# A change to a kernel

A Trainium2 kernel in raw Bass. Each change is traced through the code before it is run; then its result is given, and at the end why.

## The inputs

From the reference program:

~~~python
D_MODEL = 1024
BATCH = 1
SEQ = 256
DEPTH = 1
HEAD_DIM = 64
N_Q_HEADS = 8
N_KV_HEADS = 2
Q_PER_KV = N_Q_HEADS // N_KV_HEADS
ATTN_WIDTH = N_Q_HEADS * HEAD_DIM
KV_WIDTH = N_KV_HEADS * HEAD_DIM
WINDOW = 128
ATT_BLOCK = 128
CHUNK = 128
N_SG_GROUPS = 8
SG_GROUP_DIM = 64
SG_WIDTH = N_SG_GROUPS * SG_GROUP_DIM
SPLIT_SIZES = (ATTN_WIDTH, KV_WIDTH, KV_WIDTH, SG_WIDTH, SG_WIDTH, D_MODEL, D_MODEL)
IN_WIDTH = sum(SPLIT_SIZES)
SPLIT_POINTS = tuple(int(v) for v in np.cumsum(SPLIT_SIZES)[:-1])
N_EXPERTS = 32
TOP_K = 4
D_EXPERT = D_MODEL
SWIGLU_LIMIT = 7.0
SWIGLU_ALPHA = 1.702
MOE_BLOCK = 256
NORM_EPS = 1e-6
kernel_name = 'hybrid_gmlp_swa_sink_moe_block'
_drawn_inputs = setup_inputs
def setup_inputs(seed: int = 0) -> dict:
    key = jax.random.key(seed)
    ks = jax.random.split(key, 28)
    L, D, E, I = DEPTH, D_MODEL, N_EXPERTS, D_EXPERT
    nrm = lambda k, shape, s: jax.random.normal(k, shape, jnp.float32) * s
    gain = lambda k, shape: 1.0 + 0.05 * jax.random.normal(k, shape, jnp.float32)
    return {
        'x': nrm(ks[0], (BATCH, SEQ, D), 1.0),
        'c': nrm(ks[1], (BATCH, D), 1.0),
        'w_mod': nrm(ks[2], (L, D, 6 * D), D ** -0.5),
        'b_mod': nrm(ks[3], (L, 6 * D), 0.02),
        'g_pre_mix': gain(ks[4], (L, D)),
        'g_post_mix': gain(ks[5], (L, D)),
        'w_in': nrm(ks[6], (L, D, IN_WIDTH), D ** -0.5),
        'b_in': nrm(ks[7], (L, IN_WIDTH), 0.02),
        'attn_sinks': nrm(ks[8], (L, N_Q_HEADS), 0.5),
        'sg_ln_g': gain(ks[9], (L, SG_WIDTH)),
        'sg_ln_b': nrm(ks[10], (L, SG_WIDTH), 0.02),
        'sg_w': nrm(ks[11], (L, N_SG_GROUPS, CHUNK, CHUNK), CHUNK ** -0.5),
        'sg_b': gain(ks[12], (L, N_SG_GROUPS, CHUNK)),
        'w_br_attn': nrm(ks[13], (L, ATTN_WIDTH, D), ATTN_WIDTH ** -0.5),
        'w_br_sg': nrm(ks[14], (L, SG_WIDTH, D), SG_WIDTH ** -0.5),
        'w_out': nrm(ks[15], (L, D, D), D ** -0.5),
        'b_out': nrm(ks[16], (L, D), 0.02),
        'g_pre_ffn': gain(ks[17], (L, D)),
        'g_post_ffn': gain(ks[18], (L, D)),
        'w_router': nrm(ks[19], (L, D, E), D ** -0.5),
        'b_router': nrm(ks[20], (L, E), 0.01),
        'w_mlp1': nrm(ks[21], (L, E, D, 2 * I), D ** -0.5),
        'b_mlp1': nrm(ks[22], (L, E, 2 * I), 0.02),
        'w_mlp2': nrm(ks[23], (L, E, I, D), I ** -0.5),
        'b_mlp2': nrm(ks[24], (L, E, D), 0.02),
    }
def setup_inputs(seed=0):
    import zlib
    import numpy as np
    out = dict(_drawn_inputs(seed))
    spreads = {}
    factors = {'b_mlp1': 5.979, 'b_mlp2': 8.0}
    for name, (base, spread) in spreads.items():
        noise = np.random.default_rng([zlib.crc32(name.encode()), seed]).standard_normal(out[name].shape)
        drawn = base * np.exp(spread * noise) if base else spread * noise
        out[name] = __import__('jax').numpy.asarray(drawn.astype(out[name].dtype))
    for name, factor in factors.items():
        out[name] = (out[name] * factor).astype(out[name].dtype)
    return out
~~~

## The kernel

This version passes the check below. Parts that the changes do not touch are left out, as marked.

~~~python
from contextlib import ExitStack
import numpy as np
import concourse.bass as bass
import concourse.mybir as mybir
F32 = mybir.dt.float32
I32 = mybir.dt.int32
ACT = mybir.ActivationFunctionType
ALU = mybir.AluOpType
AX = mybir.AxisListType
P = 128
SEQ, D = 256, 1024
TT = SEQ // P
KT = D // P
HEADS, KV_HEADS, HD = 8, 2, 64
GROUPS, SGW = 8, 512
EXPERTS, TOP_K = 32, 4
BLK = 32
MAX_BLOCKS = SEQ // BLK
HALF = 512
NQ, QW = 4, D // 4
QUARTER = 32
ALPHA, LIMIT, EPS = 1.702, 7.0, 1e-6
SLOTS, PIECE = 6, KT * D
FRONT_SLOTS = 3
FAR = 1.0e30
MASKED = -1.0e30
UNROUTED = 10000.0
MOD_EARLY, IN_PIECES, MOD_LATE = [0, 1], [2, 3, 4, 5], [6, 7, 8, 9]
BR_PIECE, OUT_PIECE, FRONT_PIECES = 10, 11, 12
V_C, V_GPREMIX, V_BQ, V_BK, V_BU, V_BG, V_ROWS = 0, 8, 16, 20, 21, 25, 41
def layer_program(nc, t, out):
    ctx = ExitStack()
    with ctx:
        def sb(name, shape, dt=F32):
            return ctx.enter_context(nc.sbuf_tensor(name, shape, dt))
        def sem(name):
            return ctx.enter_context(nc.semaphore(name))
        W = sb("weight_slots", [P, SLOTS, KT, D])
        h2 = sb("h2", [P, TT, D])
        ident = sb("ident", [P, P])
        slot_iota = sb("slot_iota", [P, SEQ])
# ... lines 42 to 44 left out
        order = sb("order", [P, EXPERTS], I32)
        nblk = sb("nblk", [P, EXPERTS], I32)
# ... lines 47 to 52 left out
        mod_late = sb("mod_late", [P, 2, HALF])
        post_rows = sb("post_rows", [P, 2, HALF])
# ... lines 55 to 63 left out
        def fb(*dims):
            n = int(np.prod(dims))
            a = front[:, place[0]:place[0] + n]
            place[0] += n
            assert place[0] <= FRONT_SLOTS * PIECE, place[0]
            names = [f"d{i}" for i in range(len(dims))]
            return a if len(dims) == 1 else a.rearrange(
                f"p ({' '.join(names)}) -> p {' '.join(names)}",
                **{n: d for n, d in zip(names, dims)})
# ... lines 73 to 106 left out
        def fcols(n):
            fs[0] += n
            assert fs[0] <= 320
            return f_small[:, fs[0] - n:fs[0]]
# ... lines 111 to 115 left out
        sink8 = fcols(HEADS)
# ... lines 117 to 123 left out
        sm = [0]
        def scols(*dims):
            n = int(np.prod(dims))
            sm[0] += n
            assert sm[0] <= 456
            a = small[:, sm[0] - n:sm[0]]
            return a if len(dims) == 1 else a.rearrange("p (a b) -> p a b", a=dims[0])
        bias_router = scols(EXPERTS)
        revidx = scols(EXPERTS)
        padded = scols(TT, EXPERTS + TOP_K)
        largest = scols(TT, 2 * TOP_K)
        chosen = scols(TT, EXPERTS)
        negtop, gsum = scols(TT), scols(TT)
        blocks_f, ends = scols(EXPERTS), scols(MAX_BLOCKS - 1)
        warm = scols(1)
        key, place_f, flip = scols(EXPERTS - 2), scols(EXPERTS - 2), scols(EXPERTS - 2)
        sumsq_f, rstd_f = scols(TT), scols(TT)
        banks = ctx.enter_context(nc.psum_tensor("banks", [P, 8, 512], F32))
        big = banks[:, 4:8, :]
        bigf = big.rearrange("p b n -> p (b n)")
        mod_ps = banks[:, 3, :]
        bank_g, bank_l, bank_y, bank_x = (banks[:, b, 0:QW] for b in range(4))
        turned_g = bank_g
        y_ps = bigf.rearrange("p (t n) -> p t n", t=TT)
        sums = big.rearrange("p q (t n) -> p q t n", t=TT)
        park = nc.dram_tensor("parked", (P, (TT + 1) * D), F32).ap()
# ... lines 150 to 154 left out
        x_in, vecs_in, bmod_in, sgw_in, cols_in = map(sem, (
            "x_in", "vecs_in", "bmod_in", "sgw_in", "cols_in"))
# ... lines 157 to 163 left out
        mod_full, mod_ready = sem("mod_full"), sem("mod_ready")
        mod_evac, modT_full, late_in, lgT_full, lgT_ready = map(sem, (
            "mod_evac", "modT_full", "late_in", "lgT_full", "lgT_ready"))
        hT_dve, hT_act = sem("hT_dve"), sem("hT_act")
        z_full, z_evac = sem("z_full"), sem("z_evac")
# ... lines 169 to 176 left out
        mod_rows_ready, rowb_full, rowb_evac = map(sem, (
            "mod_rows_ready", "rowb_full", "rowb_evac"))
# ... lines 179 to 188 left out
        table_ready, front_done, parked = sem("table_ready"), sem("front_done"), sem("parked")
# ... lines 190 to 199 left out
        def piece(w):
            return w.rearrange("(k p) n -> p k n", p=P)
# ... lines 202 to 205 left out
        w2 = t["w_mlp2"].rearrange("l e (k p) n -> (l e) p k n", p=P)
        x_dram = t["x"].rearrange("b (t p) n -> p (b t) n", p=P)
        out_dram = out.rearrange("b (t p) n -> p (b t) n", p=P)
        IN_W = t["w_in"].shape[2]
        x1_back = W[:, 0, 0:TT, :]
        row_back = W[:, 0, TT, :]
        y_out = W[:, 1, 0:TT, :]
        fsq_scratch = W[:, 1, TT:2 * TT, :]
        sq_scratch = hT.rearrange("p k s -> p (k s)").rearrange("p (t n) -> p t n", t=TT)
        piece_done = [(mod_full, 1), (mod_full, 2), (z_full, 11), (z_full, 17), (z_full, 25),
                      (z_full, 31), (mod_full, 3), (mod_full, 4), (mod_full, 5), (mod_full, 6),
                      (br_full, KT), (y_full, 2 * TT)]
        block = ctx.enter_context(nc.Block())
        @block.sync
        def _(sp):
            for n in range(FRONT_PIECES):
                s = n % FRONT_SLOTS
                if n >= FRONT_SLOTS:
                    sp.wait_ge(*piece_done[n - FRONT_SLOTS])
                if n == 1:
                    sp.wait_ge(early_issued, 1)
                if n in MOD_EARLY:
                    sp.dma_start(W[:, s], w_mod[:, :, n * D:(n + 1) * D]).then_inc(slot_full[s], 16)
                elif n == IN_PIECES[0]:
                    for h in range(2):
                        sp.dma_start(W[:, s, :, h * HALF:(h + 1) * HALF],
                                     w_in[:, :, h * HALF:(h + 1) * HALF]
                                     ).then_inc((slot_full[s], in_rest_full)[h], 16)
                    sp.sem_inc(rest_may_go, 1)
                elif n in IN_PIECES:
                    a = (n - IN_PIECES[0]) * D
                    b = min(a + D, IN_W)
                    sp.dma_start(W[:, s, :, 0:b - a], w_in[:, :, a:b]).then_inc(slot_full[s], 16)
                elif n in MOD_LATE:
                    a = (n - MOD_LATE[0] + 2) * D
                    sp.dma_start(W[:, s], w_mod[:, :, a:a + D]).then_inc(slot_full[s], 16)
                elif n == BR_PIECE:
                    sp.dma_start(W[:, s, 0:4], w_br_attn).then_inc(slot_full[s], 16)
                    sp.dma_start(W[:, s, 4:8], w_br_sg).then_inc(br_sg_full, 16)
                else:
                    sp.dma_start(W[:, s], w_out).then_inc(slot_full[s], 16)
            def load(e, half, value):
                s = 3 * half
                sp.wait_ge(g_full, value)
                sp.dma_start(W[:, s], w1[e, :, :, 0:D]).then_inc(slot_full[s], 16)
                sp.wait_ge(l_full, value)
                sp.dma_start(W[:, s + 1], w1[e, :, :, D:2 * D]).then_inc(slot_full[s + 1], 16)
                sp.wait_ge(res_full, value)
                sp.dma_start(W[:, s + 2], w2[e]).then_inc(slot_full[s + 2], 16)
            sp.wait_ge(*piece_done[FRONT_PIECES - 3])
            sp.dma_start(W[:, 0], w1[0, :, :, 0:D]).then_inc(slot_full[0], 16)
            sp.wait_ge(*piece_done[FRONT_PIECES - 2])
            sp.dma_start(W[:, 1], w1[0, :, :, D:2 * D]).then_inc(slot_full[1], 16)
            sp.wait_ge(merged_ready, KT)
            sp.dma_start(W[:, 3], w1[1, :, :, 0:D]).then_inc(slot_full[3], 16)
            sp.wait_ge(*piece_done[FRONT_PIECES - 1])
            sp.dma_start(W[:, 2], w2[0]).then_inc(slot_full[2], 16)
            sp.wait_ge(x1_ready, TT)
# ... lines 264 to 291 left out
        def _(pool):
# ... lines 293 to 315 left out
            for done in (sel_ready, gsel_ready, bsel_ready):
                pool.sem_inc(done, 1)
            pool.wait_ge(table_ready, 1)
            pool.wait_ge(gates_ready, 1)
            blk = pool.alloc_register("pool_block")
            pool.reg_mov(blk, 1)
            def turns(first, end):
                with pool.Fori(first, end) as i:
# ... lines 324 to 326 left out
                    with pool.Fori(0, n) as c:
# ... lines 328 to 330 left out
                        pool.wait_ge(gsel_ready, prev)
                        pool.sem_inc(pool_waits, 1)
                        for m in range(TT):
                            last = g.tensor_tensor(
# ... lines 335 to 337 left out
                        pool.wait_ge(distance_ready, prev)
                        pool.sem_inc(pool_waits, 1)
                        g.tensor_scalar(sel[:], sel[:], 0.0, None, ALU.is_equal).then_inc(sel_ready, 1)
                        pool.wait_ge(gm_full, prev)
                        pool.wait_ge(sel_ready, this)
                        pool.sem_inc(pool_waits, 1)
                        for m in range(TT):
                            last = g.tensor_tensor(
# ... lines 346 to 349 left out
                        pool.wait_ge(l_full, prev)
                        pool.sem_inc(pool_waits, 1)
                        g.tensor_copy(bsel[:], ident[:, bass.ds(4 * e, 4)].unsqueeze(2)
                                      .to_broadcast([P, 4, BLK])).then_inc(bsel_ready, 1)
                        pool.reg_add(blk, blk, 1)
            turns(0, 2)
# ... lines 356 to 359 left out
            pool.wait_ge(gsel_ready, total)
            pool.sem_inc(pool_waits, 1)
            g.memset(sel[:], 0.0).then_inc(sel_ready, 1)
        @block.scalar
        def _(act):
            s = nc.scalar
            def spread_vector(dst, src, done):
                act.dma_start(dst, src.rearrange("(q n) -> q n", n=QW).unsqueeze(1).to_broadcast(
                    [NQ, QUARTER, QW])).then_inc(done, 16)
            b_in = t["b_in"]
            vec_loads = [
# ... lines 371 to 377 left out
                act.dma_start(x_sb[:, m, :], x_dram[:, m, :]).then_inc(x_in, 16)
            b_mod = t["b_mod"][0]
            for i in range(2):
                spread_vector(mod_early[:, i * QW:(i + 1) * QW], b_mod[i * D:(i + 1) * D], bmod_in)
            act.dma_start(sg_rows, t["sg_w"].rearrange("l g t s -> t (l g) s")).then_inc(sgw_in, 16)
            act.sem_inc(early_issued, 1)
            act.wait_ge(rest_may_go, 1)
            for dst, src in ((bias_v, b_in[:, 640:768]), (bias_vsg, b_in[:, 1280:1792]),
                             (ln_g, t["sg_ln_g"]), (ln_b, t["sg_ln_b"]), (bias_out, t["b_out"]),
                             (bias_router, t["b_router"]), (sink8, t["attn_sinks"])):
                act.dma_start(dst, src.to_broadcast([P, src.shape[1]])).then_inc(cols_in, 16)
            for half in range(2):
                act.dma_start(sg_bias[half * HD:(half + 1) * HD],
                              t["sg_b"].rearrange("l (j h) t -> (l h) j t", h=2)[half:half + 1]
                              .to_broadcast([HD, 4, P])).then_inc(cols_in, 16)
            act.dma_start(wr, t["w_router"][0].rearrange("(k p) e -> p k e", p=P)).then_inc(cols_in, 16)
            act.dma_start(b2_sb, t["b_mlp2"][0]).then_inc(cols_in, 16)
            act.dma_start(b1q[:], t["b_mlp1"].rearrange("l e (n c) -> (l e n) c", c=HALF)
                          ).then_inc(cols_in, 16)
            for i in range(4):
                spread_vector(mod_late[:, i // 2, (i % 2) * QW:(i % 2 + 1) * QW],
# ... lines 399 to 402 left out
            act.wait_ge(warm_ready, 1)
            act.wait_ge(z_full, 1)
            s.copy(vecT[:, 0:V_ROWS], banks[:, 0, 0:V_ROWS]).then_inc(z_evac, 1)
            act.wait_ge(z_evac, 1)
# ... lines 407 to 411 left out
            def root(n, dst):
                act.wait_ge(root_in, n + 1)
                s.activation(dst, dst, ACT.Sqrt).then_inc(root_out, 1)
            root(0, rstd)
            act.wait_ge(modT_full, 1)
            for i in range(2):
                last = s.copy(modT[:, KT * i:KT * (i + 1)].rearrange("p (q j) -> p j q", j=2),
                              mod_ps[:, QW * i:QW * (i + 1)].rearrange(
                                  "p (j q n) -> p j q n", j=2, q=NQ)[:, :, :, 0])
            last.then_inc(mod_ready, 1)
            act.wait_ge(xnT_full, 1)
            act.wait_ge(mod_ready, 2)
            for k in range(KT // 2, KT):
                last = s.activation(hT[:, k, :], bigf[:, k * SEQ:(k + 1) * SEQ], ACT.Identity,
                                    bias=modT[:, k:k + 1], scale=A1[:, k:k + 1])
            last.then_inc(hT_act, 1)
            for half in range(2):
                act.wait_ge(z_full, 2 + half)
                s.copy(wT[:, 4 * half:4 * half + 4, :],
                       banks[:, 1 + half, :].rearrange("p (g t) -> p g t", g=4)
                       ).then_inc(z_evac, 1)
            def z_tile(r, dst, width, func, bias):
                act.wait_ge(z_full, r + 1)
                src = banks[:, r % 3, 0:width]
                if bias is None:
                    s.copy(dst, src).then_inc(z_evac, 1)
                else:
                    s.activation(dst, src, func, bias=bias).then_inc(z_evac, 1)
            def gate_tile(j):
                z_tile(15 + j, gate_sig[:, j, :], SEQ, ACT.Sigmoid, vecT[:, V_BG + j:V_BG + j + 1])
            def exps(b, L):
                act.wait_ge(negm_ready, 2 * b + 1)
                for h in range(HEADS):
                    last = s.activation(L[:, h, :], L[:, h, :], ACT.Exp, scale=0.125,
                                        bias=negm[:, b, h:h + 1], accum_out=den[:, b, h:h + 1])
                last.then_inc(probs_exp, 1)
                act.wait_ge(negm_ready, 2 * b + 2)
                s.activation(sinkp[:, b, :], sinkp[:, b, :], ACT.Exp).then_inc(sink_exp, 1)
# ... lines 450 to 477 left out
            for i in range(2):
                act.wait_ge(rowb_full, i + 1)
                act.wait_ge(ysg_ready, 1)
                for j, r in enumerate(((0, 2), (1, 3))[i]):
                    s.copy(rows[:, r, :].rearrange("p (q n) -> p q n", q=NQ),
                           big[:, :, j * QW:(j + 1) * QW]).then_inc(rowb_evac, 1)
            for m in range(TT):
                act.wait_ge(y_biased, 2 * m + 2)
# ... lines 486 to 504 left out
            for done in (xg_evac, xgT_ready, sig_ready, actT_ready):
                act.sem_inc(done, 1)
            act.wait_ge(table_ready, 1)
            blk = act.alloc_register("act_block")
            act.reg_mov(blk, 1)
            def gathered(count, read):
                act.wait_ge(gather_full, count)
                act.wait_ge(xturn_full, read)
                s.copy(xg_rows, bank_x).then_inc(xg_evac, 1)
                act.wait_ge(xturn_full, count)
                act.wait_ge(l_full, read)
                s.copy(xgT, bank_y).then_inc(xgT_ready, 1)
# ... lines 517 to 551 left out
        def _(dve):
            v = nc.vector
            steps = [0]
            def link(ins):
                steps[0] += 1
                ins.then_inc(dve_step, 1)
                dve.wait_ge(dve_step, steps[0])
            roots = [0]
            def rstd_of(dst, sq, n):
                link(v.tensor_scalar(dst, sq, 1.0 / n, EPS, ALU.mult, ALU.add))
                v.reciprocal(dst, dst).then_inc(root_in, 1)
                roots[0] += 1
                dve.wait_ge(root_out, roots[0])
# ... lines 565 to 570 left out
            for m in range(TT):
                v.tensor_scalar(xn[:, m, :], x_sb[:, m, :], rstd[:, m:m + 1], None,
                                ALU.mult).then_inc(xn_ready, 1)
            dve.wait_ge(mod_full, 2)
            dve.wait_ge(bmod_in, 16 * 2)
            v.tensor_tensor(mod_early, mod_early, mod_ps, ALU.add).then_inc(mod_evac, 1)
            dve.wait_ge(mod_ready, 1)
            v.scalar_tensor_tensor(out=A1, in0=modT[:, 8:16], scalar=1.0,
                                   in1=vecT[:, V_GPREMIX:V_GPREMIX + KT],
                                   op0=ALU.add, op1=ALU.mult).then_inc(mod_ready, 1)
            dve.wait_ge(mod_ready, 2)
            dve.wait_ge(xnT_full, 1)
            for k in range(KT // 2):
                last = v.tensor_scalar(hT[:, k, :], bigf[:, k * SEQ:(k + 1) * SEQ], A1[:, k:k + 1],
                                       modT[:, k:k + 1], ALU.mult, ALU.add)
            last.then_inc(hT_dve, 1)
            dve.wait_ge(cols_in, 16 * 12)
            link(v.tensor_scalar(sink8, sink8, 8.0, None, ALU.mult))
            dve.wait_ge(z_evac, 9)
            v.tensor_tensor(v_tok, v_tok, bias_v.unsqueeze(1).to_broadcast([P, TT, P]),
                            ALU.add).then_inc(v_ready, 1)
            def logits(b, L, src, dist_b):
                dve.wait_ge(scores_full, b + 1)
                for h in range(HEADS):
                    slope = 2.0 ** (-8.0 * (h + 1) / HEADS)
                    last = v.scalar_tensor_tensor(out=L[:, h, :], in0=dist_b, scalar=-8.0 * slope,
                                                  in1=src[:, (h % 2) * 4 + h // 2, :], op0=ALU.mult, op1=ALU.add)
                last.then_inc(logits_ready, 1)
                dve.wait_ge(logits_ready, b + 1)
                link(v.tensor_reduce(mx[:, b, :], L, AX.X, ALU.max))
                link(v.tensor_tensor(mx[:, b, :], mx[:, b, :], sink8, ALU.max))
                v.tensor_scalar(negm[:, b, :], mx[:, b, :], -0.125, None,
                                ALU.mult).then_inc(negm_ready, 1)
                dve.wait_ge(negm_ready, 2 * b + 1)
                v.scalar_tensor_tensor(out=sinkp[:, b, :], in0=sink8, scalar=0.125,
                                       in1=negm[:, b, :], op0=ALU.mult,
                                       op1=ALU.add).then_inc(negm_ready, 1)
            def probs(b, L, width):
                dve.wait_ge(probs_exp, b + 1)
                dve.wait_ge(sink_exp, b + 1)
                link(v.tensor_tensor(den[:, b, :], den[:, b, :], sinkp[:, b, :], ALU.add))
                link(v.reciprocal(den[:, b, :], den[:, b, :]))
                v.tensor_tensor(L, L, den[:, b, :].unsqueeze(2).to_broadcast([P, HEADS, width]),
                                ALU.mult).then_inc(probs_ready, 1)
            dve.wait_ge(consts_ready, 4)
            v.tensor_scalar(ends, slot_iota[:, 1:MAX_BLOCKS], float(BLK), 0.5, ALU.mult, ALU.add)
            logits(0, L1, bigf.rearrange("p (h k) -> p h k", h=HEADS), dist)
            dve.wait_ge(z_evac, 15)
            for m in range(TT):
                v.tensor_tensor(v_sg[:, m, :], v_sg[:, m, :], bias_vsg,
                                ALU.add).then_inc(vsg_biased, 1)
            logits(1, L0, bigf[:, 0:1024].rearrange("p (h k) -> p h k", h=HEADS), dist[:, P:2 * P])
            for m in range(TT):
                dve.wait_ge(vsg_gelu, m + 1)
                link(v.bn_stats(stats[:, m, :], v_sg[:, m, :]))
                link(v.bn_aggr(mv[:, m, :], stats[:, m, :]))
            rstd_of(ln_rstd, mv[:, :, 1], 1)
            for m in range(TT):
                link(v.tensor_scalar(v_sg[:, m, :], v_sg[:, m, :], mv[:, m, 0:1],
                                     ln_rstd[:, m:m + 1], ALU.subtract, ALU.mult))
                link(v.tensor_tensor(v_sg[:, m, :], v_sg[:, m, :], ln_g, ALU.mult))
                v.tensor_tensor(v_sg[:, m, :], v_sg[:, m, :], ln_b, ALU.add).then_inc(vsg_ready, 1)
            probs(0, L1, 2 * P)
            probs(1, L0, P)
            dve.wait_ge(late_in, 16 * 7)
            dve.wait_ge(mod_full, 4)
            link(v.tensor_tensor(mod_late[:, 0, :], mod_late[:, 0, :], mod_ps, ALU.add))
            dve.sem_inc(mod_evac, 1)
            v.tensor_tensor(mod_late[:, 0, 0:QW], mod_late[:, 0, 0:QW], post_rows[:, 0, 0:QW],
                            ALU.mult).then_inc(mod_rows_ready, 1)
            dve.wait_ge(mix_full, 1)
            link(v.tensor_tensor(
                ysgT.rearrange("p j (b q) -> p j b q", b=2),
                bigf[:, 0:1024].rearrange("p (j b q) -> p j b q", j=4, b=2),
                sg_bias.unsqueeze(2).to_broadcast([P, 4, 2, P]), ALU.add))
            v.tensor_tensor(ysgT, ysgT, uT, ALU.mult).then_inc(ysg_ready, 1)
            dve.wait_ge(mod_full, 6)
            link(v.tensor_tensor(mod_late[:, 1, :], mod_late[:, 1, :], mod_ps, ALU.add))
            v.scalar_tensor_tensor(out=mod_late[:, 1, 0:QW], in0=mod_late[:, 1, 0:QW], scalar=1.0,
                                   in1=post_rows[:, 1, 0:QW], op0=ALU.add, op1=ALU.mult)
            v.tensor_tensor(mod_late[:, 1, QW:2 * QW], mod_late[:, 1, QW:2 * QW],
                            post_rows[:, 1, QW:2 * QW], ALU.mult).then_inc(mod_rows_ready, 1)
            for n in range(KT):
                dve.wait_ge(br_full, n + 1)
                if n:
                    dve.wait_ge(merged_ready, n)
                src = banks[:, n % 3, :]
                v.tensor_tensor(mT[:, n, :], src[:, 0:SEQ], gate_sig[:, n, :],
                                ALU.mult).then_inc(dve_step, 1)
                v.tensor_tensor(branch, src[:, SEQ:2 * SEQ], gate_sig[:, 8 + n, :],
                                ALU.mult).then_inc(dve_step, 1)
# ... lines 662 to 696 left out
            link(last)
            v.tensor_scalar(negtop, largest[:, :, TOP_K], -1.0, None, ALU.mult).then_inc(negtop_ready, 1)
            dve.wait_ge(gexp_ready, 1)
            for m in range(TT):
                last = v.match_replace(padded[:, m, :], largest[:, m, :], padded[:, m, :], MASKED)
            link(last)
            v.tensor_scalar(chosen, lg, MASKED, None, ALU.is_equal).then_inc(chosen_ready, 1)
            dve.wait_ge(chosen_ready, 1)
            v.memset(y_sb, 0.0).then_inc(res_ready, 1)
# ... lines 706 to 716 left out
            full_blocks = post_rows[:].rearrange("p i n -> p (i n)")[:, 0:EXPERTS * (MAX_BLOCKS - 1)
                                                                     ].rearrange("p (e j) -> p e j", e=EXPERTS)
            over = [P, EXPERTS, MAX_BLOCKS - 1]
            link(v.tensor_tensor(full_blocks, pos_ps[:, 2, :].unsqueeze(2).to_broadcast(over),
                                 ends.unsqueeze(1).to_broadcast(over), ALU.is_gt))
            link(v.tensor_reduce(blocks_f, full_blocks, AX.X, ALU.add))
            link(v.tensor_scalar(blocks_f, blocks_f, 1.0, None, ALU.add))
            link(v.scalar_tensor_tensor(out=key, in0=pos_ps[:, 2, 2:EXPERTS], scalar=float(EXPERTS),
                                        in1=revidx[:, 2:EXPERTS], op0=ALU.mult, op1=ALU.add))
            R = EXPERTS - 2
            square = [P, R, R]
            grid = post_rows[:].rearrange("p i n -> p (i n)")[:, 0:R * R].rearrange(
                "p (a b) -> p a b", a=R)
            link(v.tensor_tensor(grid, key.unsqueeze(1).to_broadcast(square),
                                 key.unsqueeze(2).to_broadcast(square), ALU.is_gt))
            link(v.tensor_reduce(place_f, grid, AX.X, ALU.add))
            link(v.tensor_scalar(flip, place_f, -4.0, 2.0 * R - 5.0, ALU.mult, ALU.add))
            link(v.scalar_tensor_tensor(out=flip, in0=place_f, scalar=R / 2 - 1.5, in1=flip,
                                        op0=ALU.is_gt, op1=ALU.mult))
            link(v.scalar_tensor_tensor(out=place_f, in0=place_f, scalar=2.0, in1=flip,
                                        op0=ALU.mult, op1=ALU.add))
            v.tensor_copy(nblk[:, 0:2], blocks_f[:, 0:2])
            v.tensor_copy(order[:, 0:2], slot_iota[:, 0:2]).then_inc(table_ready, 1)
            link(v.tensor_scalar(place_f, place_f, 2.0, 0.0, ALU.add, ALU.max))
            for table, values in ((order, slot_iota[:, 2:EXPERTS]), (nblk, blocks_f[:, 2:EXPERTS])):
                link(v.tensor_tensor(grid, slot_iota[:, 0:R].unsqueeze(2).to_broadcast(square),
                                     place_f.unsqueeze(1).to_broadcast(square), ALU.is_equal))
                link(v.tensor_tensor(grid, grid, values.unsqueeze(1).to_broadcast(square),
                                     ALU.mult))
                link(v.tensor_reduce(key, grid, AX.X, ALU.add))
                link(v.tensor_copy(table[:, 2:EXPERTS], key))
            dve.sem_inc(order_ready, 1)
            for done in (g_ready, l_ready, gl_ready, act_ready):
                dve.sem_inc(done, 1)
            blk = dve.alloc_register("dve_block")
            dve.reg_mov(blk, 1)
            def turns(first, end):
                with dve.Fori(first, end) as i:
                    n = dve.value_load(nblk[0:1, bass.ds(i, 1)], min_val=1, max_val=MAX_BLOCKS)
                    with dve.Fori(0, n) as _c:
                        prev = dve.snap(blk)
                        this = dve.snap(prev + 1)
                        dve.wait_ge(g_full, this)
                        v.tensor_scalar(gbuf, bank_g, LIMIT, None, ALU.min).then_inc(g_ready, 1)
                        dve.wait_ge(l_full, this)
                        dve.wait_ge(act_ready, prev)
                        v.tensor_scalar(lbuf, bank_l, LIMIT, -LIMIT, ALU.min,
                                        ALU.max).then_inc(l_ready, 1)
                        dve.wait_ge(l_ready, this)
                        dve.wait_ge(g_ready, this)
# ... lines 767 to 786 left out
        def _(pe):
            mm, tr = nc.tensor.matmul, nc.tensor.transpose
            def piece_in(n):
                pe.wait_ge(slot_full[n % FRONT_SLOTS], 16 * (n // FRONT_SLOTS + 1))
                return W[:, n % FRONT_SLOTS]
            pe.wait_ge(consts_ready, 1)
            pe.wait_ge(vecs_in, 16 * 6)
            tr(banks[:, 0, 0:V_ROWS], vec_rows[0:V_ROWS, :],
               ident[0:V_ROWS, 0:V_ROWS]).then_inc(z_full, 1)
            def modulation(i, n):
                w = piece_in(n)
                at = (i % 2) * QW
                for k in range(KT):
                    for q in range(NQ):
                        last = mm(mod_ps[q * QUARTER:(q + 1) * QUARTER, at:at + QW],
                                  cact[:, k:k + 1].to_broadcast([P, QUARTER]),
                                  w[:, k, q * QW:(q + 1) * QW], start=(k == 0),
                                  stop=(k == KT - 1))
                last.then_inc(mod_full, 1)
            pe.wait_ge(cact_ready, 1)
            modulation(0, MOD_EARLY[0])
# ... lines 808 to 813 left out
            modulation(1, MOD_EARLY[1])
            pe.wait_ge(mod_evac, 1)
            for j in range(4):
                last = tr(mod_ps[:, j * P:(j + 1) * P], mod_early[:, j * P:(j + 1) * P], ident[:])
            last.then_inc(modT_full, 1)
            pe.wait_ge(sgw_in, 16)
            for half in range(2):
                for g in range(4):
                    last = tr(banks[:, 1 + half, g * P:(g + 1) * P],
                              sg_rows[:, 4 * half + g, :], ident[:])
                last.then_inc(z_full, 1)
            pe.wait_ge(hT_dve, 1)
            pe.wait_ge(hT_act, 1)
            def z_bank(r):
                pe.wait_ge(z_evac, r - 2)
                return banks[:, r % 3, :]
            def z_transposed(r, w, cols):
                b = z_bank(r)
                for k in range(KT):
                    last = mm(b[:, 0:SEQ], w[:, k, cols], hT[:, k, :], start=(k == 0),
                              stop=(k == KT - 1))
                last.then_inc(z_full, 1)
            w = piece_in(IN_PIECES[0])
            for j in range(4):
# ... lines 838 to 841 left out
            for m in range(TT):
                for k in range(KT):
                    last = mm(b[:, m * P:(m + 1) * P], hT[:, k, m * P:(m + 1) * P],
                              w[:, k, 640:768], start=(k == 0), stop=(k == KT - 1))
            last.then_inc(z_full, 1)
            for j in range(2):
                z_transposed(9 + j, w, slice(768 + j * P, 768 + (j + 1) * P))
            def scores(b, width):
                pe.wait_ge(z_evac, 8)
                pe.wait_ge(k_swapped, 1)
                q = slice(P, 2 * P) if b == 0 else slice(0, P)
                for h in range(HEADS):
                    part = slice((h % 2) * HD, (h % 2 + 1) * HD)
                    keys = kT if h % 2 == h // 4 else kT_swapped
                    at = ((h % 2) * 4 + h // 2) * width
                    last = mm(bigf[:, at:at + width], qT[part, h // 2, q],
                              keys[part, 0:width], start=True, stop=True)
                last.then_inc(scores_full, 1)
            scores(0, 2 * P)
            w = piece_in(IN_PIECES[1])
            for j in range(2):
                z_transposed(11 + j, w, slice(j * P, (j + 1) * P))
            for m in range(TT):
                b = z_bank(13 + m)
                for k in range(KT):
                    last = mm(b, hT[:, k, m * P:(m + 1) * P], w[:, k, 256:768], start=(k == 0),
                              stop=(k == KT - 1))
                last.then_inc(z_full, 1)
            for j in range(2):
                z_transposed(15 + j, w, slice(768 + j * P, 768 + (j + 1) * P))
            pe.wait_ge(logits_ready, 1)
            scores(1, P)
            w = piece_in(IN_PIECES[2])
            for j in range(8):
                z_transposed(17 + j, w, slice(j * P, (j + 1) * P))
            w = piece_in(IN_PIECES[3])
            for j in range(6):
                z_transposed(25 + j, w, slice(j * P, (j + 1) * P))
            pe.wait_ge(probs_ready, 2)
            tiles = [L0[:, h, :] for h in range(HEADS)] + [
                L1[:, h, kb * P:(kb + 1) * P] for h in range(HEADS) for kb in range(2)]
            for r in range(3):
                if r == 0:
                    pe.wait_ge(logits_ready, 2)
                if r == 2:
                    pe.wait_ge(pT_evac, 1)
                b = 1024 * (r % 2)
                for i in range(8):
                    last = tr(bigf[:, b + i * P:b + (i + 1) * P], tiles[8 * r + i], ident[:])
                last.then_inc(pT_full, 1)
                if r == 1:
                    pe.wait_ge(mod_ready, 1)
                    modulation(2, MOD_LATE[0])
            modulation(3, MOD_LATE[1])
            pe.wait_ge(v_ready, 1)
            pe.wait_ge(pT_evac, 3)
            for h in range(HEADS):
                vh = slice((h // 4) * HD, (h // 4 + 1) * HD)
                rows_h = slice((h % 2) * HD, (h % 2 + 1) * HD)
                at = 1024 + (h // 2) * SEQ
                mm(bigf[rows_h, at:at + P], v_tok[:, 0, vh], pT[:, h, :], start=True, stop=True)
                for kb in range(2):
                    last = mm(bigf[rows_h, at + P:at + 2 * P], v_tok[:, kb, vh],
                              pT[:, 8 + 2 * h + kb, :], start=(kb == 0), stop=(kb == 1))
            last.then_inc(att_full, 1)
            pe.wait_ge(vsg_ready, TT)
            pe.wait_ge(masked_w, 1)
            for g in range(GROUPS):
                rows_g = slice((g % 2) * HD, (g % 2 + 1) * HD)
                for m in range(TT):
                    at = (g // 2) * SEQ + m * P
                    last = mm(bigf[rows_g, at:at + P], v_sg[:, m, g * HD:(g + 1) * HD], wT[:, g, :],
                              start=True, stop=True)
            last.then_inc(mix_full, 1)
            pe.wait_ge(mod_evac, 2)
            modulation(4, MOD_LATE[2])
            def spread_over_partitions(i):
                pe.wait_ge(mod_rows_ready, i + 1)
                for q in range(NQ):
                    row = slice(q * QUARTER, q * QUARTER + 1)
                    last = mm(big[:, q, :], ones[row, :], mod_late[row, i, :], start=True, stop=True)
                last.then_inc(rowb_full, 1)
            pe.wait_ge(att_evac, 1)
            pe.wait_ge(ysg_ready, 1)
            spread_over_partitions(0)
            modulation(5, MOD_LATE[3])
            w = piece_in(BR_PIECE)
            pe.wait_ge(br_sg_full, 16)
            pe.wait_ge(z_evac, 31)
            for n in range(KT):
                if n >= 3:
                    pe.wait_ge(merged_ready, n - 2)
                if n == 2:
                    pe.wait_ge(rowb_evac, 2)
                    spread_over_partitions(1)
# ... lines 937 to 972 left out
            E = EXPERTS
# ... lines 974 to 984 left out
            def open_sums(quarters):
                for q in quarters:
                    for m in range(TT):
                        last = mm(sums[:, q, m, :], gT[:, m, :], b2_sb[:, q * QW:(q + 1) * QW],
                                  start=(m == 0), stop=False, skip_group_check=True)
                return last
            open_sums((0, 1))
            for done in (xturn_full, gm_full, g_full, l_full, aturn_full, res_full, combined,
                         gather_full):
                pe.sem_inc(done, 1)
            pe.wait_ge(table_ready, 1)
            blk = pe.alloc_register("pe_block")
            pe.reg_mov(blk, 1)
            part = [slice(q * BLK, (q + 1) * BLK) for q in range(NQ)]
            cols = [slice(q * QW, (q + 1) * QW) for q in range(NQ)]
            def gather():
                for m in range(TT):
                    for q in range(NQ):
                        last = mm(bank_x[part[q], :], sel[:, m, :], h2[:, m, cols[q]],
                                  start=(m == 0), stop=(m == TT - 1))
                last.then_inc(gather_full, 1)
            def combine(stop):
                for m in range(TT):
                    for q in range(NQ):
                        last = mm(sums[:, q, m, :], gm[part[q], m, :], y_sb[part[q], :],
                                  start=False, stop=stop, skip_group_check=True)
                last.then_inc(combined, 1)
            def turn(bank, rows_sb, full):
                for j in range(2):
                    last = tr(bank[:, j * P:(j + 1) * P], rows_sb[:, j * P:(j + 1) * P], ident[:])
                last.then_inc(full, 1)
            def layer(bank, w, turned, bias_row, full):
                if bias_row is not None:
                    for q in range(NQ):
                        mm(bank[part[q], :], bsel[:, bias_row + q // 2, :],
                           b1q[:, (q % 2) * QW:(q % 2 + 1) * QW], start=True, stop=False)
                for k in range(KT):
                    at = (k % 2) * P + (k // 2) * BLK
                    for q in range(NQ):
                        last = mm(bank[part[q], :], turned[:, at:at + BLK], w[:, k, cols[q]],
                                  start=(bias_row is None and k == 0), stop=(k == KT - 1))
                last.then_inc(full, 1)
            def expert_block(base, full):
                prev = pe.snap(blk)
                this = pe.snap(prev + 1)
# ... lines 1030 to 1032 left out
                pe.wait_ge(xgT_ready, this)
                pe.wait_ge(slot_full[base], full)
                layer(bank_g, W[:, base], xgT, 0, g_full)
                pe.wait_ge(sel_ready, following)
                gather()
                pe.wait_ge(actT_ready, prev)
                pe.wait_ge(slot_full[base + 1], full)
                layer(bank_l, W[:, base + 1], xgT, 2, l_full)
                pe.wait_ge(res_ready, prev)
# ... lines 1042 to 1053 left out
                pe.wait_ge(xgT_ready, following)
                pe.wait_ge(slot_full[base + 2], full)
                layer(bank_y, W[:, base + 2], actT, None, res_full)
                pe.reg_add(blk, blk, 1)
# ... lines 1058 to 1064 left out
            def turns(i):
                for half in range(2):
                    n = pe.value_load(nblk[0:1, bass.ds(2 * i + half, 1)], min_val=1,
                                      max_val=MAX_BLOCKS)
                    first = FRONT_PIECES // FRONT_SLOTS + 1 if half == 0 else 1
                    full = pe.snap(16 * i + 16 * first)
                    with pe.Fori(0, n) as _c:
                        expert_block(3 * half, full)
# ... lines 1073 to 1080 left out
_INS = ["x", "c", "w_mod", "b_mod", "g_pre_mix", "g_post_mix", "w_in", "b_in", "attn_sinks",
        "sg_ln_g", "sg_ln_b", "sg_w", "sg_b", "w_br_attn", "w_br_sg", "w_out", "b_out",
        "g_pre_ffn", "g_post_ffn", "w_router", "b_router", "w_mlp1", "b_mlp1", "w_mlp2", "b_mlp2"]
def kernel(**inputs):
    import concourse.bacc as bacc
    from concourse.bass_utils import run_bass_kernel_spmd
    nc = bacc.Bacc("TRN2", target_bir_lowering=False, num_devices=1, dynamic_dma_scratch_size=64)
    arrays, t = {}, {}
    for name in _INS:
        a = np.ascontiguousarray(inputs[name])
        arrays[name] = a
        t[name] = nc.dram_tensor(name, a.shape, F32, kind="ExternalInput").ap()
    out = nc.dram_tensor("out", (1, SEQ, D), F32, kind="ExternalOutput").ap()
    layer_program(nc, t, out)
    r = run_bass_kernel_spmd(nc, [arrays], core_ids=[0])
    return r.results[0]["out"]
~~~

## The check

Each version is built for the chip and then run in the instruction-level simulator with its race detector on. The run must end, and the outputs must be finite and agree with the reference within bounds. A version can fail by a data race, a semaphore race, a deadlock, NaN or inf, wrong values, a read of memory that it has not written, or a refusal by the build. The simulator fills memory that was never written with NaN and refuses most reads of bytes that still belong to an earlier tile.

## Change 1, to the kernel above

~~~diff
--- before.py
+++ after.py
@@ -25,9 +25,14 @@
 FAR = 1.0e30
 MASKED = -1.0e30
 UNROUTED = 10000.0
-MOD_EARLY, IN_PIECES, MOD_LATE = [0, 1], [2, 3, 4, 5], [6, 7, 8, 9]
+MOD_EARLY, IN_PIECES, MOD_LATE = [0, 1], [2, 4, 6, 8], [3, 5, 7, 9]
 BR_PIECE, OUT_PIECE, FRONT_PIECES = 10, 11, 12
 V_C, V_GPREMIX, V_BQ, V_BK, V_BU, V_BG, V_ROWS = 0, 8, 16, 20, 21, 25, 41
+RANKS = EXPERTS - 2
+FULL_RANKS = [(7 * k + 6) % (RANKS // 2) for k in range(RANKS // 2)]
+EMPTY_RANKS = list(range(RANKS - 1, RANKS // 2 - 1, -1))
+RANK_OF_TURN = [EMPTY_RANKS[0]] + [r for full, empty in zip(FULL_RANKS, EMPTY_RANKS[1:] + [None])
+                                   for r in (full, empty) if r is not None]
 def layer_program(nc, t, out):
     ctx = ExitStack()
     with ctx:
@@ -136,7 +141,7 @@
         negtop, gsum = scols(TT), scols(TT)
         blocks_f, ends = scols(EXPERTS), scols(MAX_BLOCKS - 1)
         warm = scols(1)
-        key, place_f, flip = scols(EXPERTS - 2), scols(EXPERTS - 2), scols(EXPERTS - 2)
+        key, rank, turn_rank = scols(RANKS), scols(RANKS), scols(RANKS)
         sumsq_f, rstd_f = scols(TT), scols(TT)
         banks = ctx.enter_context(nc.psum_tensor("banks", [P, 8, 512], F32))
         big = banks[:, 4:8, :]
@@ -212,8 +217,8 @@
         y_out = W[:, 1, 0:TT, :]
         fsq_scratch = W[:, 1, TT:2 * TT, :]
         sq_scratch = hT.rearrange("p k s -> p (k s)").rearrange("p (t n) -> p t n", t=TT)
-        piece_done = [(mod_full, 1), (mod_full, 2), (z_full, 11), (z_full, 17), (z_full, 25),
-                      (z_full, 31), (mod_full, 3), (mod_full, 4), (mod_full, 5), (mod_full, 6),
+        piece_done = [(mod_full, 1), (mod_full, 2), (z_full, 11), (mod_full, 3), (z_full, 17),
+                      (mod_full, 4), (z_full, 25), (mod_full, 5), (z_full, 31), (mod_full, 6),
                       (br_full, KT), (y_full, 2 * TT)]
         block = ctx.enter_context(nc.Block())
         @block.sync
@@ -233,11 +238,11 @@
                                      ).then_inc((slot_full[s], in_rest_full)[h], 16)
                     sp.sem_inc(rest_may_go, 1)
                 elif n in IN_PIECES:
-                    a = (n - IN_PIECES[0]) * D
+                    a = IN_PIECES.index(n) * D
                     b = min(a + D, IN_W)
                     sp.dma_start(W[:, s, :, 0:b - a], w_in[:, :, a:b]).then_inc(slot_full[s], 16)
                 elif n in MOD_LATE:
-                    a = (n - MOD_LATE[0] + 2) * D
+                    a = (MOD_LATE.index(n) + 2) * D
                     sp.dma_start(W[:, s], w_mod[:, :, a:a + D]).then_inc(slot_full[s], 16)
                 elif n == BR_PIECE:
                     sp.dma_start(W[:, s, 0:4], w_br_attn).then_inc(slot_full[s], 16)
@@ -384,7 +389,7 @@
             act.wait_ge(rest_may_go, 1)
             for dst, src in ((bias_v, b_in[:, 640:768]), (bias_vsg, b_in[:, 1280:1792]),
                              (ln_g, t["sg_ln_g"]), (ln_b, t["sg_ln_b"]), (bias_out, t["b_out"]),
-                             (bias_router, t["b_router"]), (sink8, t["attn_sinks"])):
+                             (bias_router, t["b_router"]), (turn_rank, t["rank_of_turn"]), (sink8, t["attn_sinks"])):
                 act.dma_start(dst, src.to_broadcast([P, src.shape[1]])).then_inc(cols_in, 16)
             for half in range(2):
                 act.dma_start(sg_bias[half * HD:(half + 1) * HD],
@@ -584,7 +589,7 @@
                 last = v.tensor_scalar(hT[:, k, :], bigf[:, k * SEQ:(k + 1) * SEQ], A1[:, k:k + 1],
                                        modT[:, k:k + 1], ALU.mult, ALU.add)
             last.then_inc(hT_dve, 1)
-            dve.wait_ge(cols_in, 16 * 12)
+            dve.wait_ge(cols_in, 16 * 13)
             link(v.tensor_scalar(sink8, sink8, 8.0, None, ALU.mult))
             dve.wait_ge(z_evac, 9)
             v.tensor_tensor(v_tok, v_tok, bias_v.unsqueeze(1).to_broadcast([P, TT, P]),
@@ -620,6 +625,12 @@
                 v.tensor_tensor(v_sg[:, m, :], v_sg[:, m, :], bias_vsg,
                                 ALU.add).then_inc(vsg_biased, 1)
             logits(1, L0, bigf[:, 0:1024].rearrange("p (h k) -> p h k", h=HEADS), dist[:, P:2 * P])
+            dve.wait_ge(late_in, 16 * 7)
+            dve.wait_ge(mod_full, 4)
+            link(v.tensor_tensor(mod_late[:, 0, :], mod_late[:, 0, :], mod_ps, ALU.add))
+            dve.sem_inc(mod_evac, 1)
+            v.tensor_tensor(mod_late[:, 0, 0:QW], mod_late[:, 0, 0:QW], post_rows[:, 0, 0:QW],
+                            ALU.mult).then_inc(mod_rows_ready, 1)
             for m in range(TT):
                 dve.wait_ge(vsg_gelu, m + 1)
                 link(v.bn_stats(stats[:, m, :], v_sg[:, m, :]))
@@ -632,24 +643,18 @@
                 v.tensor_tensor(v_sg[:, m, :], v_sg[:, m, :], ln_b, ALU.add).then_inc(vsg_ready, 1)
             probs(0, L1, 2 * P)
             probs(1, L0, P)
-            dve.wait_ge(late_in, 16 * 7)
-            dve.wait_ge(mod_full, 4)
-            link(v.tensor_tensor(mod_late[:, 0, :], mod_late[:, 0, :], mod_ps, ALU.add))
-            dve.sem_inc(mod_evac, 1)
-            v.tensor_tensor(mod_late[:, 0, 0:QW], mod_late[:, 0, 0:QW], post_rows[:, 0, 0:QW],
-                            ALU.mult).then_inc(mod_rows_ready, 1)
+            dve.wait_ge(mod_full, 6)
+            link(v.tensor_tensor(mod_late[:, 1, :], mod_late[:, 1, :], mod_ps, ALU.add))
+            v.scalar_tensor_tensor(out=mod_late[:, 1, 0:QW], in0=mod_late[:, 1, 0:QW], scalar=1.0,
+                                   in1=post_rows[:, 1, 0:QW], op0=ALU.add, op1=ALU.mult)
+            v.tensor_tensor(mod_late[:, 1, QW:2 * QW], mod_late[:, 1, QW:2 * QW],
+                            post_rows[:, 1, QW:2 * QW], ALU.mult).then_inc(mod_rows_ready, 1)
             dve.wait_ge(mix_full, 1)
             link(v.tensor_tensor(
                 ysgT.rearrange("p j (b q) -> p j b q", b=2),
                 bigf[:, 0:1024].rearrange("p (j b q) -> p j b q", j=4, b=2),
                 sg_bias.unsqueeze(2).to_broadcast([P, 4, 2, P]), ALU.add))
             v.tensor_tensor(ysgT, ysgT, uT, ALU.mult).then_inc(ysg_ready, 1)
-            dve.wait_ge(mod_full, 6)
-            link(v.tensor_tensor(mod_late[:, 1, :], mod_late[:, 1, :], mod_ps, ALU.add))
-            v.scalar_tensor_tensor(out=mod_late[:, 1, 0:QW], in0=mod_late[:, 1, 0:QW], scalar=1.0,
-                                   in1=post_rows[:, 1, 0:QW], op0=ALU.add, op1=ALU.mult)
-            v.tensor_tensor(mod_late[:, 1, QW:2 * QW], mod_late[:, 1, QW:2 * QW],
-                            post_rows[:, 1, QW:2 * QW], ALU.mult).then_inc(mod_rows_ready, 1)
             for n in range(KT):
                 dve.wait_ge(br_full, n + 1)
                 if n:
@@ -723,24 +728,16 @@
             link(v.tensor_scalar(blocks_f, blocks_f, 1.0, None, ALU.add))
             link(v.scalar_tensor_tensor(out=key, in0=pos_ps[:, 2, 2:EXPERTS], scalar=float(EXPERTS),
                                         in1=revidx[:, 2:EXPERTS], op0=ALU.mult, op1=ALU.add))
-            R = EXPERTS - 2
+            R = RANKS
             square = [P, R, R]
             grid = post_rows[:].rearrange("p i n -> p (i n)")[:, 0:R * R].rearrange(
                 "p (a b) -> p a b", a=R)
             link(v.tensor_tensor(grid, key.unsqueeze(1).to_broadcast(square),
                                  key.unsqueeze(2).to_broadcast(square), ALU.is_gt))
-            link(v.tensor_reduce(place_f, grid, AX.X, ALU.add))
-            link(v.tensor_scalar(flip, place_f, -4.0, 2.0 * R - 5.0, ALU.mult, ALU.add))
-            link(v.scalar_tensor_tensor(out=flip, in0=place_f, scalar=R / 2 - 1.5, in1=flip,
-                                        op0=ALU.is_gt, op1=ALU.mult))
-            link(v.scalar_tensor_tensor(out=place_f, in0=place_f, scalar=2.0, in1=flip,
-                                        op0=ALU.mult, op1=ALU.add))
-            v.tensor_copy(nblk[:, 0:2], blocks_f[:, 0:2])
-            v.tensor_copy(order[:, 0:2], slot_iota[:, 0:2]).then_inc(table_ready, 1)
-            link(v.tensor_scalar(place_f, place_f, 2.0, 0.0, ALU.add, ALU.max))
+            link(v.tensor_reduce(rank, grid, AX.X, ALU.add))
             for table, values in ((order, slot_iota[:, 2:EXPERTS]), (nblk, blocks_f[:, 2:EXPERTS])):
-                link(v.tensor_tensor(grid, slot_iota[:, 0:R].unsqueeze(2).to_broadcast(square),
-                                     place_f.unsqueeze(1).to_broadcast(square), ALU.is_equal))
+                link(v.tensor_tensor(grid, turn_rank.unsqueeze(2).to_broadcast(square),
+                                     rank.unsqueeze(1).to_broadcast(square), ALU.is_equal))
                 link(v.tensor_tensor(grid, grid, values.unsqueeze(1).to_broadcast(square),
                                      ALU.mult))
                 link(v.tensor_reduce(key, grid, AX.X, ALU.add))
@@ -858,6 +855,8 @@
                               keys[part, 0:width], start=True, stop=True)
                 last.then_inc(scores_full, 1)
             scores(0, 2 * P)
+            pe.wait_ge(mod_ready, 1)
+            modulation(2, MOD_LATE[0])
             w = piece_in(IN_PIECES[1])
             for j in range(2):
                 z_transposed(11 + j, w, slice(j * P, (j + 1) * P))
@@ -871,12 +870,16 @@
                 z_transposed(15 + j, w, slice(768 + j * P, 768 + (j + 1) * P))
             pe.wait_ge(logits_ready, 1)
             scores(1, P)
+            modulation(3, MOD_LATE[1])
             w = piece_in(IN_PIECES[2])
             for j in range(8):
                 z_transposed(17 + j, w, slice(j * P, (j + 1) * P))
+            pe.wait_ge(mod_evac, 2)
+            modulation(4, MOD_LATE[2])
             w = piece_in(IN_PIECES[3])
             for j in range(6):
                 z_transposed(25 + j, w, slice(j * P, (j + 1) * P))
+            modulation(5, MOD_LATE[3])
             pe.wait_ge(probs_ready, 2)
             tiles = [L0[:, h, :] for h in range(HEADS)] + [
                 L1[:, h, kb * P:(kb + 1) * P] for h in range(HEADS) for kb in range(2)]
@@ -889,10 +892,6 @@
                 for i in range(8):
                     last = tr(bigf[:, b + i * P:b + (i + 1) * P], tiles[8 * r + i], ident[:])
                 last.then_inc(pT_full, 1)
-                if r == 1:
-                    pe.wait_ge(mod_ready, 1)
-                    modulation(2, MOD_LATE[0])
-            modulation(3, MOD_LATE[1])
             pe.wait_ge(v_ready, 1)
             pe.wait_ge(pT_evac, 3)
             for h in range(HEADS):
@@ -913,8 +912,6 @@
                     last = mm(bigf[rows_g, at:at + P], v_sg[:, m, g * HD:(g + 1) * HD], wT[:, g, :],
                               start=True, stop=True)
             last.then_inc(mix_full, 1)
-            pe.wait_ge(mod_evac, 2)
-            modulation(4, MOD_LATE[2])
             def spread_over_partitions(i):
                 pe.wait_ge(mod_rows_ready, i + 1)
                 for q in range(NQ):
@@ -924,7 +921,6 @@
             pe.wait_ge(att_evac, 1)
             pe.wait_ge(ysg_ready, 1)
             spread_over_partitions(0)
-            modulation(5, MOD_LATE[3])
             w = piece_in(BR_PIECE)
             pe.wait_ge(br_sg_full, 16)
             pe.wait_ge(z_evac, 31)
@@ -1090,6 +1086,8 @@
         a = np.ascontiguousarray(inputs[name])
         arrays[name] = a
         t[name] = nc.dram_tensor(name, a.shape, F32, kind="ExternalInput").ap()
+    arrays["rank_of_turn"] = np.array([RANK_OF_TURN], dtype=np.float32)
+    t["rank_of_turn"] = nc.dram_tensor("rank_of_turn", (1, RANKS), F32, kind="ExternalInput").ap()
     out = nc.dram_tensor("out", (1, SEQ, D), F32, kind="ExternalOutput").ap()
     layer_program(nc, t, out)
     r = run_bass_kernel_spmd(nc, [arrays], core_ids=[0])
~~~

### Trace

1. The hunks in diff order.
- Constants: pieces 2, 4, 6, 8 become w_in and 3, 5, 7, 9 become late w_mod. `RANKS` and `RANK_OF_TURN` are new.
- `scols`: `key, rank, turn_rank` replace `key, place_f, flip`, same widths.
- `piece_done`: thresholds reordered. SP loop: column offsets come from `IN_PIECES.index(n)` and `MOD_LATE.index(n)`.
- ACT: one more `cols_in` load, into `turn_rank`. DVE: `cols_in` wait goes 12 to 13.
- DVE: the mod_late row 0 block moves up behind `logits(1)`; row 1 moves ahead of `mix_full`.
- DVE table: the flip arithmetic goes, and with it the two copies to `nblk[:, 0:2]` and `order[:, 0:2]`.
- PE: `modulation(2..5)` move between the z tiles, in bank 3.
- Host: the `rank_of_turn` DRAM input.

2. Slots. Is a slot overwritten while still in use? Piece n sits in slot n % 3 and waits for piece n-3. Piece 3 (slot 0) waits `mod_full` 1, piece 4 `mod_full` 2, piece 5 `z_full` 11. `z_full` after tile r is r+1, so 11 is tile 10, the last user of piece 2. Piece 6 waits `mod_full` 3 (piece 3), piece 7 waits 17 (tile 16, last of piece 4), piece 8 `mod_full` 4, piece 9 `z_full` 25 (tile 24), piece 10 `mod_full` 5, piece 11 `z_full` 31 (tile 30). Expert weights for slot 0 then wait `mod_full` 6. Every threshold is its piece's last reader.

3. Sizes. `IN_W` is 3840. Piece 8 has index 3, a = 3072, b = 3840, 768 columns, which are the six tiles 25 to 30. Piece 9 reads w_mod from 5·1024 to 6144. `piece_in` counts: piece 5 wants 32 on slot 2, after piece 2's first half gave 16 (the second half goes to `in_rest_full`). These agree.

4. PE order against SP order. PE takes pieces 2, 3, 4, and so on to 9. SP issues them in that order, each needing only PE work earlier than its own consumer: piece 6 needs `modulation(2)`, which stands right after `scores(0)`. No cycle between these two.

5. Bank 3. May `modulation(2)` overwrite what ACT still reads? `pe.wait_ge(mod_ready, 1)` stands in front, and ACT increments it on its last modT copy. `modulation(3)` writes the other 256 columns. Its start flag clears written bits across the bank, as the Trainium skill's PSUM page states, but not the data, and `modulation(2)`'s group is finished by then. `modulation(4)` waits `mod_evac` 2, which DVE gives after the linked read of `mod_ps`. Row 1 is read after `mod_full` 6. The z tiles use banks 0 to 2 and scores use 4 to 7. Ordered.

6. Could the moved DVE waits stall? DVE waits `mod_full` 4 after `logits(1)`. PE reaches `modulation(3)` after `scores(1)`, which needs `logits_ready` 1, given by `logits(0)`. PE then waits `mod_evac` 2 before tile 25, and DVE gives that before it needs `vsg_gelu` or the `root`. `modulation(5)` precedes PE's `probs_ready` wait. The ACT order of tiles is partly left out, but the new DVE wait itself needs only PE work up to `modulation(3)`. The suspicion closes on the printed lines.

7. mod_late. Row 0 is added under `link`, multiplied, then `mod_rows_ready` becomes 1; row 1 brings it to 2. `spread_over_partitions(0)` and `(1)` wait 1 and 2. `post_rows` becomes the scratch for `grid` only much later on DVE. Order kept.

8. `cols_in`. The loads number 8 in the loop, 2 of sg_bias, then wr, b2 and b1q: 13 in all. The wait of 16·13 admits only the full set. `turn_rank` is [P, 30] from a (1, 30) tensor with broadcast, written by that DMA before the DVE wait.

9. Rank permutation. `(7k + 6) % 15` for 15 values gives 6, 13, 5, ..., each once, because 7 and 15 share no factor. The empties run 29 down to 15. The list has 1 + 15 + 14 = 30 entries, one of each rank. `grid[a, b]` marks turn a against expert b, and the sum over b picks one value. `table[:, 2:EXPERTS]` receives 30 values. `key` is overwritten only after linked reads.

10. Now the deleted table lines. Before, `v.tensor_copy(order[:, 0:2], slot_iota[:, 0:2]).then_inc(table_ready, 1)` was the printed increment of `table_ready`. The diff deletes it along with `v.tensor_copy(nblk[:, 0:2], blocks_f[:, 0:2])`. Does anything replace them? The loop over `(order, nblk)` increments only `dve_step` through `link`; after it come `dve.sem_inc(order_ready, 1)` and increments of `g_ready, l_ready, gl_ready, act_ready`. None is `table_ready`.

11. The waiters remain: `pool.wait_ge(table_ready, 1)`, `act.wait_ge(table_ready, 1)` and `pe.wait_ge(table_ready, 1)`. With the value at 0 all three stand there for ever. `order_ready` is a different semaphore. Could a left-out line increment `table_ready`? No printed line does, and a second increment would have let the old waits pass before the copies; the verdict rests on the printed lines.

12. DVE meanwhile. It enters `turns` and does `value_load(nblk[0:1, bass.ds(i, 1)])`. If the first trip has i = 0, entry 0 has no printed writer now, since only columns 2 to 31 are filled. So a read of never-written bytes is also present on DVE, with a loop count that means nothing. If a trip starts, `dve.wait_ge(g_full, this)` wants 2. PE adds its initial 1 before `table_ready` and then stops, so `g_full` stays at 1 and DVE stops too.

13. Weighing. The front half's reordering is sound. Two faults come from the one deletion: three engines wait on a semaphore that no printed line raises, certain on every schedule, and DVE loads an unwritten count. The load may be reported first if the simulator checks the value; filled memory alone would not stop the run, whereas the missing increment always does. The forecast is a hang at `table_ready`, with the unwritten `nblk` read as the second possibility.

Verdict before the run: it deadlocks (chance of passing: 3 in 100).

### Result

The version read memory that it had not written, or went out of bounds.

~~~text
RuntimeError: Attempt to read data for sbuf tensor nblk (id: 14) accessed memory that's uninitialized
~~~

## Trying a fix

Steps 10 to 12 found this fault: the uninitialized read of `nblk` (id 14) fits step 12's `value_load`, and steps 10 and 11's missing `table_ready` stands behind it. A repair restores both deleted column copies and that increment, after `blocks_f`, before DVE's `turns`.

~~~diff
--- before.py
+++ after.py
@@ -736,4 +736,6 @@
                                  key.unsqueeze(2).to_broadcast(square), ALU.is_gt))
             link(v.tensor_reduce(rank, grid, AX.X, ALU.add))
+            v.tensor_copy(nblk[:, 0:2], blocks_f[:, 0:2])
+            v.tensor_copy(order[:, 0:2], slot_iota[:, 0:2]).then_inc(table_ready, 1)
             for table, values in ((order, slot_iota[:, 2:EXPERTS]), (nblk, blocks_f[:, 2:EXPERTS])):
                 link(v.tensor_tensor(grid, turn_rank.unsqueeze(2).to_broadcast(square),
~~~

Columns 0 and 1 of both tables get written, the two-pass loop fills columns 2 to 31, and `table_ready` reaches 1 for its three printed waiters. The copies read finished `blocks_f` and constant `slot_iota`, and the linked table steps follow them as before. No count or space total changes. The remaining risk is a fault that the stop hid, such as a left-out wait that still counts 12 loads on `cols_in`; the front's orderings otherwise trace cleanly. Chance of passing: 88 in 100.

The patched version passed the check.

The pass confirms that two column copies and their increment of `table_ready` were all the failing version lacked for this check; the patched version was not run on a chip. The patch cures the fault: it writes the missing entries and raises the semaphore. It adds no wait and keeps the reordered front half and the rank table. The message names `nblk` but no engine, and the calls of DVE's `turns` are left out, so it is inferred that the read is Vector's.

## Why change 1 failed

The check decides the case: a read of memory that the version has not written is a failure, raised at the read. Before the change, Vector's own two copies stood ahead of its loop in program order and filled the entries.

A chip would be harmed too (not run): Vector would take its loop count from whatever bytes the table held, and three engines would stay at their waits, with no printed increment left.

The trace in hindsight. Steps 10 to 12 reach both consequences of the deletion; the ranking fails. Step 12 is right that entry 0 has no printed writer. Step 13 then says "filled memory alone would not stop the run". That was assumed against the check, which lists a read of memory not written as a failure in itself.

Step 13 grants that the load may be reported first, yet it ranks the hang first without working out which event comes earlier. A hang shows only when no engine can go on. Vector does not wait for `table_ready` on the printed lines; it raises its own semaphores and meets `value_load` before `dve.wait_ge(g_full, this)`. No printed wait on the three stalled engines holds it back there, so the read comes before a standstill can be found. The printed order showed this before the run, provided that the left-out call of `turns` begins at entry 0 or 1.

Step 11 argues too much: a second increment would have endangered the old waits only if it could come before the copies. The pass of the patched version agrees with the recounts in steps 2, 3, 8 and 9 (slot thresholds, 768 columns, 13 loads, 30 ranks).

To carry over. When a change deletes a block that both fills table entries and raises a semaphore, list the readers of each and find which engine reaches its read without waiting on that semaphore or on an engine that is stalled at it. In a checker that refuses unwritten reads, that read is reported before the hang of the waiting engines.
